# Re-timing of the opening weight group: norm-factor broadcast, parameter and conv-B state turns, and the PE order chain

A Trainium2 kernel in Tile, reviewed for correctness before it was run.

## The reference

~~~python
import jax, jax.numpy as jnp
from jax import lax
import numpy as np
D_MODEL = 2048
BATCH = 1
SEQ = 256
DEPTH = 1
DEC_BATCH = 8
DEC_SEQ = 8
PAST_LEN = 2048
PAGE_SIZE = 128
D_A = D_MODEL
D_B = D_MODEL
CONV_A_WIDTH = 3
CONV_B_WIDTH = 31
D_FF = ((8 * D_MODEL // 3 + 255) // 256) * 256
RMS_EPS = 1e-6
LN_EPS = 1e-5
IN_SPLITS = [D_A, 2 * D_A, 3 * D_A, 3 * D_A + D_B, 3 * D_A + 2 * D_B, 3 * D_A + 2 * D_B + D_MODEL]
N_IN = 3 * D_A + 2 * D_B + 2 * D_MODEL
kernel_name = "hybrid_shortconv_conformerconv_decode_step"
def _rmsnorm(x, g):
    xf = x.astype(jnp.float32)
    y = xf * lax.rsqrt(jnp.mean(xf * xf, axis=-1, keepdims=True) + RMS_EPS)
    return (y * g.astype(jnp.float32)).astype(x.dtype)
def _layernorm(x, g, b):
    xf = x.astype(jnp.float32)
    mu = jnp.mean(xf, axis=-1, keepdims=True)
    xc = xf - mu
    var = jnp.mean(xc * xc, axis=-1, keepdims=True)
    y = xc * lax.rsqrt(var + LN_EPS) * g.astype(jnp.float32) + b.astype(jnp.float32)
    return y.astype(x.dtype)
def _causal_depthwise(x, buf, w):
    width, ch = w.shape
    xp = jnp.concatenate([buf.astype(x.dtype), x], axis=1)
    y = lax.conv_general_dilated(
        xp, w.astype(x.dtype)[:, None, :], window_strides=(1,), padding='VALID',
        dimension_numbers=('NWC', 'WIO', 'NWC'), feature_group_count=ch)
    return y, xp[:, xp.shape[1] - (width - 1):]
def _layer(x, buf_a, buf_b, norm_mix_g, w_in, conv_a_w, w_out_a, conv_b_w, conv_b_bias,
           ln_b_g, ln_b_b, w_out_b, w_o, norm_ffn_g, w_gate, w_up, w_down):
    h = _rmsnorm(x, norm_mix_g)
    proj = jnp.einsum('btd,dn->btn', h, w_in)
    b_a, c_a, v_a, glu_a, glu_b, gate_a, gate_b = jnp.split(proj, IN_SPLITS, axis=-1)
    conv_a, new_a = _causal_depthwise(c_a * v_a, buf_a, conv_a_w)
    y_a = jnp.einsum('btc,cd->btd', b_a * conv_a, w_out_a)
    u = glu_a * jax.nn.sigmoid(glu_b)
    conv_b, new_b = _causal_depthwise(u, buf_b, conv_b_w)
    z = jax.nn.silu(_layernorm(conv_b + conv_b_bias, ln_b_g, ln_b_b))
    y_b = jnp.einsum('btc,cd->btd', z, w_out_b)
    merged = jax.nn.sigmoid(gate_a) * y_a + jax.nn.sigmoid(gate_b) * y_b
    x = x + jnp.einsum('btd,de->bte', merged, w_o)
    h2 = _rmsnorm(x, norm_ffn_g)
    ff = jax.nn.silu(jnp.einsum('btd,df->btf', h2, w_gate)) * jnp.einsum('btd,df->btf', h2, w_up)
    x = x + jnp.einsum('btf,fd->btd', ff, w_down)
    return x, new_a, new_b
def setup_inputs(seed: int = 0) -> dict:
    key = jax.random.key(seed)
    ks = jax.random.split(key, 20)
    f32 = jnp.float32
    nrm = lambda k, shape, scale: jax.random.normal(k, shape, f32) * scale
    return {
        "x_prompt": nrm(ks[0], (BATCH, SEQ, D_MODEL), 1.0),
        "x_sample": nrm(ks[1], (DEC_BATCH, DEC_SEQ, D_MODEL), 1.0),
        "state_conv_a": nrm(ks[2], (DEPTH, DEC_BATCH, CONV_A_WIDTH - 1, D_A), 0.5),
        "state_conv_b": nrm(ks[3], (DEPTH, DEC_BATCH, CONV_B_WIDTH - 1, D_B), 0.5),
        "norm_mix_g": 1.0 + nrm(ks[4], (DEPTH, D_MODEL), 0.02),
        "w_in": nrm(ks[5], (DEPTH, D_MODEL, N_IN), D_MODEL ** -0.5),
        "conv_a_w": nrm(ks[6], (DEPTH, CONV_A_WIDTH, D_A), CONV_A_WIDTH ** -0.5),
        "w_out_a": nrm(ks[7], (DEPTH, D_A, D_MODEL), D_A ** -0.5),
        "conv_b_w": nrm(ks[8], (DEPTH, CONV_B_WIDTH, D_B), CONV_B_WIDTH ** -0.5),
        "conv_b_bias": nrm(ks[9], (DEPTH, D_B), 0.02),
        "ln_b_g": 1.0 + nrm(ks[10], (DEPTH, D_B), 0.02),
        "ln_b_b": nrm(ks[11], (DEPTH, D_B), 0.02),
        "w_out_b": nrm(ks[12], (DEPTH, D_B, D_MODEL), D_B ** -0.5),
        "w_o": nrm(ks[13], (DEPTH, D_MODEL, D_MODEL), D_MODEL ** -0.5),
        "norm_ffn_g": 1.0 + nrm(ks[14], (DEPTH, D_MODEL), 0.02),
        "w_gate": nrm(ks[15], (DEPTH, D_MODEL, D_FF), D_MODEL ** -0.5),
        "w_up": nrm(ks[16], (DEPTH, D_MODEL, D_FF), D_MODEL ** -0.5),
        "w_down": nrm(ks[17], (DEPTH, D_FF, D_MODEL), D_FF ** -0.5),
        "final_norm_g": 1.0 + nrm(ks[18], (D_MODEL,), 0.02),
    }
def reference(x_prompt, x_sample, state_conv_a, state_conv_b, norm_mix_g, w_in, conv_a_w, w_out_a,
              conv_b_w, conv_b_bias, ln_b_g, ln_b_b, w_out_b, w_o, norm_ffn_g, w_gate, w_up, w_down,
              final_norm_g):
    xp, xs = x_prompt, x_sample
    pa, pb, sa, sb = [], [], [], []
    for l in range(DEPTH):
        params = (norm_mix_g[l], w_in[l], conv_a_w[l], w_out_a[l], conv_b_w[l], conv_b_bias[l],
                  ln_b_g[l], ln_b_b[l], w_out_b[l], w_o[l], norm_ffn_g[l], w_gate[l], w_up[l], w_down[l])
        zero_a = jnp.zeros((xp.shape[0], CONV_A_WIDTH - 1, D_A), xp.dtype)
        zero_b = jnp.zeros((xp.shape[0], CONV_B_WIDTH - 1, D_B), xp.dtype)
        xp, na, nb = _layer(xp, zero_a, zero_b, *params)
        pa.append(na)
        pb.append(nb)
        xs, ma, mb = _layer(xs, state_conv_a[l], state_conv_b[l], *params)
        sa.append(ma)
        sb.append(mb)
    y_prompt = _rmsnorm(xp, final_norm_g)
    y_sample = _rmsnorm(xs, final_norm_g)
    return (y_prompt, y_sample, jnp.stack(pa), jnp.stack(pb), jnp.stack(sa), jnp.stack(sb))
_drawn_inputs = setup_inputs
def setup_inputs(seed=0):
    import zlib
    import numpy as np
    out = dict(_drawn_inputs(seed))
    spreads = {}
    factors = {'conv_b_bias': 4.284,
     'ln_b_g': 7.909,
     'ln_b_b': 8.0,
     'norm_ffn_g': 4.273,
     'final_norm_g': 2.845}
    for name, (base, spread) in spreads.items():
        noise = np.random.default_rng([zlib.crc32(name.encode()), seed]).standard_normal(out[name].shape)
        drawn = base * np.exp(spread * noise) if base else spread * noise
        out[name] = __import__('jax').numpy.asarray(drawn.astype(out[name].dtype))
    for name, factor in factors.items():
        out[name] = (out[name] * factor).astype(out[name].dtype)
    return out
~~~

## The kernel before

This version passed the check below.

~~~python
from contextlib import ExitStack
import concourse.bass as bass
import concourse.tile as tile
from concourse import mybir
from concourse.masks import make_identity
from concourse._compat import with_exitstack
F32 = mybir.dt.float32
F32R = mybir.dt.float32r
I32 = mybir.dt.int32
AF = mybir.ActivationFunctionType
ALU = mybir.AluOpType
PSUM = bass.MemoryType.PSUM
P = 128
D = 2048
NC = D // P
T = 320
TP = 256
SB, SS = 8, 8
TS = SB * SS
WA, WB = 3, 31
DFF = 5632
NF = DFF // P
RMS_EPS = 1e-6
LN_EPS = 1e-5
KP = 4
NB = 256
RAW_BUFS = 5
SPL_BUFS = 3
SLOTS = 100
DMA_AHEAD = 4
SPL_AHEAD = 2
@with_exitstack
def trunk_kernel(ctx: ExitStack, tc: tile.TileContext, a):
    nc = tc.nc
    ve, ac, te = nc.vector, nc.scalar, nc.tensor
    const = ctx.enter_context(tc.tile_pool(name="const", bufs=1))
    io = ctx.enter_context(tc.tile_pool(name="io", bufs=1))
    wp = ctx.enter_context(tc.tile_pool(name="wp", bufs=SPL_BUFS))
    cp = ctx.enter_context(tc.tile_pool(name="cp", bufs=SLOTS))
    sm = ctx.enter_context(tc.tile_pool(name="sm", bufs=1))
    ps_acc = ctx.enter_context(tc.tile_pool(name="ps_acc", bufs=6, space=PSUM))
    ps_t = ctx.enter_context(tc.tile_pool(name="ps_t", bufs=2, space=PSUM))
    uid = [0]
    def nm(s):
        uid[0] += 1
        return f"{s}_{uid[0]}"
    def slot(s, dt=F32, shape=(P, T)):
        return cp.tile(list(shape), dt, tag="c", name=nm(s))
    def rows3(s):
        pair = io.tile([P, 2, D], F32, tag="pair", name=nm(s))
        one = io.tile([P, D], F32, tag="one", name=nm(s))
        return pair, [pair[:, 0, :], pair[:, 1, :], one]
    def pst(s, shape=(P, 512)):
        return ps_t.tile(list(shape), F32, tag="t", name=nm(s))
    xs_v = a["x_sample"].rearrange("b t d -> (b t) d")
    blk = [(0, P), (P, P), (2 * P, TS)]
    HD = D // 2
    xpair, xt = rows3("xt")
    xpv = a["x_prompt"][0].rearrange("(i p) d -> p i d", p=P)
    def load_x(c0, c1, queues):
        hs = slice(c0 * P, c1 * P)
        queues[0].dma_start(out=xpair[:, :, hs], in_=xpv[:, :, hs])
        queues[1].dma_start(out=xt[2][:TS, hs], in_=xs_v[:, hs])
    sp, aq = nc.sync, nc.scalar
    nc.gpsimd.memset(xt[2][TS:P, :], 0.0)
    load_x(0, 2, (sp, aq))
    grow = const.tile([NC, P], F32, name="grow")
    aq.dma_start(out=grow, in_=a["norm_mix_g"].rearrange("o (c p) -> (o c) p", p=P))
    idle = slot("idle", F32R)
    ve.memset(idle.bitcast(F32), 0.0)
    o = pst("spin")
    for _ in range(10):
        first = te.matmul(o[:, :T], idle[:, 0:P], idle, start=True, stop=True, skip_group_check=True).ins
    ident = const.tile([P, P], F32, name="ident")
    make_identity(nc, ident)
    ones = const.tile([P, P], F32, name="ones")
    nc.gpsimd.memset(ones, 1.0)
    warm = const.tile([P, 1], F32, name="warm")
    ac.activation(out=warm, in_=ones[:, 0:1], func=AF.Sigmoid)
    gmix = const.tile([P, NC], F32, name="gmix")
    with tc.issue_after(first):
        pp = pst("pp")
        te.transpose(out=pp[:, 0:NC], in_=grow, identity=ident[:NC, :NC])
    gm = ve.tensor_copy(out=gmix, in_=pp[:, 0:NC]).ins
    prow = const.tile([P, 5, P], F32, name="prow")
    prm = const.tile([P, 5 * P], F32, name="prm")
    def load_params():
        with tc.issue_after(last_load[0].ins):
            fetch_params()
    def fetch_params():
        r0 = 16
        for n, rows in (("norm_ffn_g", 16), ("conv_b_bias", 16), ("ln_b_g", 16), ("ln_b_b", 16)):
            nc.sync.dma_start(out=prow[r0 : r0 + rows, 0, :], in_=a[n].rearrange("o (c p) -> (o c) p", p=P))
            r0 += rows
        nc.sync.dma_start(out=prow[0:16, 0, :], in_=a["final_norm_g"].rearrange("(c p) -> c p", p=P))
        nc.sync.dma_start(out=prow[80:128, 0, :], in_=a["conv_a_w"].rearrange("o j (c p) -> (o j c) p", p=P))
        cbv = a["conv_b_w"].rearrange("o j (c p) -> (o j c) p", p=P)
        nc.sync.dma_start(out=prow[:, 1:4, :], in_=cbv[0:384].rearrange("(t q) p -> q t p", q=P))
        nc.sync.dma_start(out=prow[0:112, 4, :], in_=cbv[384:496])
    def turn_params():
        pp = pst("pp")
        for t in range(4):
            te.transpose(out=pp[:, t * P : (t + 1) * P], in_=prow[:, t, :], identity=ident)
        ve.tensor_copy(out=prm[:, 0:512], in_=pp)
        pp = pst("pp")
        te.transpose(out=pp[:, 0:112], in_=prow[0:112, 4, :], identity=ident[:112, :112])
        ve.tensor_copy(out=prm[:, 512:624], in_=pp[:, 0:112])
    def col(i):
        return prm[:, i : i + 1]
    g_mix = lambda c: gmix[:, c : c + 1]
    g_fin = lambda c: col(c)
    g_ffn = lambda c: col(16 + c)
    b_cb = lambda c: col(32 + c)
    g_ln = lambda c: col(48 + c)
    b_ln = lambda c: col(64 + c)
    w_ca = lambda j, c: col(80 + j * 16 + c)
    w_cb = lambda j, c: col(128 + j * 16 + c)
    pieces = []
    units = []
    def unit(w, n0, k0, nk, acts, post, nj=2):
        u = {"post": post, "acts": acts, "nk": nk, "nj": nj, "pieces": []}
        for k in range(0, nk, KP):
            q = {"w": w, "n0": n0, "k0": k0 + k, "ka": k, "n": min(KP, nk - k), "nb": nj * P}
            u["pieces"].append(len(pieces))
            pieces.append(q)
        units.append(u)
    def group(specs):
        us = []
        for w, n0, acts, post in specs:
            us.append({"post": post, "acts": acts, "nk": NC, "nj": 2, "pieces": []})
            units.append(us[-1])
        for k in range(0, NC, KP):
            for u, (w, n0, _, _) in zip(us, specs):
                u["pieces"].append(len(pieces))
                pieces.append({"w": w, "n0": n0, "k0": k, "ka": k, "n": KP, "nb": NB})
        return us
    nload = [0]
    after_load = {}
    last_load = [None]
    nsplit = [0]
    def load_to(i):
        while nload[0] <= min(i, len(pieces) - 1):
            q = pieces[nload[0]]
            n, nb = q["n"], q["nb"]
            r = wp.tile([P, KP, NB], F32, tag="raw", bufs=RAW_BUFS, name=nm("raw"))
            step = 2 if nload[0] == 0 else n
            for k in range(0, n, step):
                r0 = (q["k0"] + k) * P
                last_load[0] = nc.sync.dma_start(
                    out=r[:, k : k + step, :nb],
                    in_=q["w"][r0 : r0 + step * P, q["n0"] : q["n0"] + nb].rearrange("(k p) n -> p k n", p=P),
                )
                if (nload[0], k) in after_load:
                    after_load[nload[0], k]()
            q["raw"] = r
            nload[0] += 1
    def split_to(i):
        while nsplit[0] <= min(i, len(pieces) - 1):
            q = pieces[nsplit[0]]
            load_to(nsplit[0])
            n, nb = q["n"], q["nb"]
            h = wp.tile([P, KP, NB], F32R, tag="whi", name=nm("whi"))
            l = wp.tile([P, KP, NB], F32R, tag="wlo", name=nm("wlo"))
            q["hi"], q["lo"] = h, l
            if nsplit[0]:
                split(q, 0, n)
            nsplit[0] += 1
    def split(q, k0, k1):
        ks, nb = slice(k0, k1), q["nb"]
        ac.copy(out=q["hi"][:, ks, :nb], in_=q["raw"][:, ks, :nb])
        ve.tensor_tensor(
            out=q["lo"][:, ks, :nb], in0=q["raw"][:, ks, :nb], in1=q["hi"][:, ks, :nb].bitcast(F32), op=ALU.subtract
        )
    late = []
    def flush_late():
        for f in late:
            f()
        late.clear()
    bg = []
    credit = [0.0]
    def pump(us):
        credit[0] = min(credit[0], 0.0) + us
        while bg and credit[0] > 0:
            c, f = bg.pop(0)
            f()
            credit[0] -= c
    def drain():
        pump(1e9)
        credit[0] = 0.0
    def begin(u):
        acc = [ps_acc.tile([P, 512], F32, tag="acc", name=nm("acc")) for _ in range(u["nj"])]
        hi, lo = u["acts"]()
        nk = u["nk"]
        def prod(q, k, j):
            kk = q["ka"] + k
            wh = q["hi"][:, k, j * P : (j + 1) * P]
            wl = q["lo"][:, k, j * P : (j + 1) * P]
            o = acc[j][:, :T]
            te.matmul(o, wh, hi[kk], start=(kk == 0), stop=False)
            te.matmul(o, wh, lo[kk], start=False, stop=False)
            return te.matmul(o, wl, hi[kk], start=False, stop=(kk == nk - 1)).ins
        return acc, prod
    last_mm = [first]
    def run_group(us, at):
        on = [begin(u) for u in us]
        for r in range(NC // KP):
            for m, u in enumerate(us):
                pi = u["pieces"][r]
                load_to(pi + DMA_AHEAD)
                acc, prod = on[m]
                for k in range(KP):
                    at(r, m, k)
                    if k == (2 if pi == 0 else 0):
                        with tc.issue_after(x_last["ac"]), tc.issue_after(x_last["ve"]):
                            split_to(pi + 1)
                    with tc.issue_after(last_mm[0]):
                        for j in range(2):
                            last = prod(pieces[pi], k, j)
                    last_mm[0] = last
                if r == NC // KP - 1:
                    u["post"](acc)
    def run(u, budget, pre=None, ahead=SPL_AHEAD):
        acc, prod = begin(u)
        for n, pi in enumerate(u["pieces"]):
            load_to(pi + DMA_AHEAD)
            if pre:
                pre(n)
            split_to(pi + ahead)
            q = pieces[pi]
            for k in range(q["n"]):
                for j in range(u["nj"]):
                    prod(q, k, j)
            if n == 0:
                flush_late()
            pump(budget)
        u["post"](acc)
    def hilo(val, s):
        h = slot(s + "h", F32R)
        l = slot(s + "l", F32R)
        ac.copy(out=h, in_=val)
        ve.tensor_tensor(out=l, in0=val, in1=h.bitcast(F32), op=ALU.subtract)
        return h, l
    def rsqrt(v, y, t, shape):
        s = tuple(slice(0, x) for x in shape)
        vv, yy, tt = v[s], y[s], t[s]
        ve.tensor_scalar(out=tt.bitcast(I32), in0=vv.bitcast(I32), scalar1=1, scalar2=None, op0=ALU.logical_shift_right)
        ve.tensor_scalar(
            out=yy.bitcast(I32), in0=tt.bitcast(I32), scalar1=-1.0, scalar2=float(0x5F3759DF), op0=ALU.mult, op1=ALU.add
        )
        for _ in range(3):
            ve.tensor_tensor(out=tt, in0=yy, in1=vv, op=ALU.mult)
            ve.scalar_tensor_tensor(out=tt, in0=tt, scalar=-0.5, in1=yy, op0=ALU.mult, op1=ALU.mult)
            ve.scalar_tensor_tensor(out=yy, in0=tt, scalar=1.5, in1=yy, op0=ALU.add, op1=ALU.mult)
    def csum(dst, src, c):
        if c == 0:
            ve.tensor_copy(out=dst, in_=src)
        else:
            ve.tensor_tensor(out=dst, in0=dst, in1=src, op=ALU.add)
    xs = tc.dram_tile([NC, P, T], F32, name="x_scratch")
    ss = sm.tile([P, 3], F32, name="ss")
    sq4 = sm.tile([P, 3, 4], F32, name="sq4")
    rst = sm.tile([P, 3], F32, name="rst")
    rtmp = sm.tile([P, 3], F32, name="rtmp")
    rb = sm.tile([P, T], F32, name="rb")
    xc = [None] * NC
    x_last = {}
    r_hi, r_lo = [None] * NC, [None] * NC
    h_hi, h_lo = [None] * NC, [None] * NC
    def x_chunk(c):
        px = pst("px")
        with tc.issue_after(last_mm[0]):
            for i, (t0, _) in enumerate(blk):
                last_mm[0] = te.transpose(
                    out=px[:, t0 : t0 + P], in_=xt[i][:, c * P : (c + 1) * P], identity=ident
                ).ins
        r_hi[c] = slot("rh", F32R)
        r_lo[c] = slot("rl", F32R)
        x_last["ac"] = ac.activation(out=r_hi[c], in_=px[:, :T], func=AF.Copy, scale=g_mix(c)).ins
        x_last["ve"] = ve.scalar_tensor_tensor(
            out=r_lo[c], in0=px[:, :T], scalar=g_mix(c), in1=r_hi[c].bitcast(F32), op0=ALU.mult, op1=ALU.subtract
        ).ins
        xc[c] = slot("xc")
        if c % 2:
            ve.tensor_copy(out=xc[c], in_=px[:, :T])
        else:
            ac.copy(out=xc[c], in_=px[:, :T])
    def x_squares(q):
        with tc.issue_after(x_last["ve"]), tc.issue_after(x_last["ac"]):
            for i in range(3):
                v = xt[i][:, q * 4 * P : (q + 1) * 4 * P]
                if i == 1:
                    ve.scalar_tensor_tensor(
                        out=v, in0=v, scalar=1.0, in1=v, op0=ALU.mult, op1=ALU.mult, accum_out=sq4[:, i, q : q + 1]
                    )
                else:
                    ac.activation(out=v, in_=v, func=AF.Square, accum_out=sq4[:, i, q : q + 1])
    def x_factor():
        ve.tensor_reduce(out=ss, in_=sq4, axis=mybir.AxisListType.X, op=ALU.add)
        ve.tensor_scalar(out=ss, in0=ss, scalar1=1.0 / D, scalar2=RMS_EPS, op0=ALU.mult, op1=ALU.add)
        rsqrt(ss, rst, rtmp, (P, 3))
        rps = pst("rps")
        for i, (t0, n) in enumerate(blk):
            dg = slot("dg", shape=(P, P))
            ve.tensor_scalar(out=dg[:n, :n], in0=ident[:n, :n], scalar1=rst[:n, i : i + 1], scalar2=None, op0=ALU.mult)
            te.matmul(rps[:, t0 : t0 + n], ones[:n, :], dg[:n, :n], start=(i == 0), stop=(i == 2), skip_group_check=True)
        ve.tensor_copy(out=rb, in_=rps[:, :T])
    def x_norm(c):
        with tc.issue_after(last_load[0].ins):
            nc.sync.dma_start(out=xs[c], in_=xc[c])
        hr = slot("hr")
        ve.scalar_tensor_tensor(out=hr, in0=xc[c], scalar=g_mix(c), in1=rb, op0=ALU.mult, op1=ALU.mult)
        h_hi[c], h_lo[c] = hilo(hr, "h")
    acts_r = lambda: (r_hi, r_lo)
    acts_h = lambda: (h_hi, h_lo)
    lnacc = sm.tile([P, T], F32, name="lnacc")
    mid = []
    def load_states(b):
        if not mid:
            mid.extend((io.tile([P, 2, D], F32, tag="pair", name=nm("win")), io.tile([P, D], F32, tag="one", name=nm("stb"))))
        sbv = a["state_conv_b"].rearrange("o b j d -> (o b j) d").rearrange("(i r) d -> r i d", i=2)
        with tc.issue_after(last_load[0].ins):
            nc.sync.dma_start(out=stb(b)[:120], in_=sbv[:, :, b * NB : (b + 1) * NB])
    def stb(b):
        return mid[1].rearrange("p (g i n) -> p g i n", g=4, i=2)[:, b % 4]
    def states_through():
        with tc.issue_after(last_load[0].ins):
            nc.sync.dma_start(out=a["new_b_s"][0, :, 0 : WB - 1 - SS, :], in_=a["state_conv_b"][0, :, SS : WB - 1, :])
    w_in = a["w_in"][0]
    O_B, O_C, O_V, O_GA, O_GB, O_SA, O_SB = (i * D for i in range(7))
    cb = [None] * NC
    sg = {}
    ex = [None] * NC
    def conv_b_tasks(c, up, st):
        tasks = []
        win = []
        def first():
            w = mid[0][:, c % 2, : (T // SS) * 40].rearrange("p (g k) -> p g k", k=40)
            win.append(w)
            nc.gpsimd.memset(w[:, 0:4, 0:32], 0.0)
            ub = up.rearrange("p (g t) -> p g t", t=SS)
            for i in range(5):
                g0 = 4 - i
                g1 = T // SS if i == 4 else TP // SS
                ac.copy(out=w[:, g0:g1, 8 * i : 8 * i + 8], in_=ub[:, 0 : g1 - g0, :])
            ac.copy(out=w[:, TP // SS :, 2:32], in_=st)
            cb[c] = slot("cb")
            ac.activation(out=cb[c], in_=up, func=AF.Identity, scale=w_cb(WB - 1, c), bias=b_cb(c))
        def tap(j):
            o = cb[c].rearrange("p (g t) -> p g t", t=SS)
            ve.scalar_tensor_tensor(out=o, in0=win[0][:, :, j + 2 : j + 10], scalar=w_cb(j, c), in1=o, op0=ALU.mult, op1=ALU.add)
        tasks.append((0.1, first))
        for j in range(WB - 2, -1, -1):
            tasks.append((0.42, lambda j=j: tap(j)))
        tasks.append((0.4, lambda: csum(lnacc, cb[c], c)))
        return tasks
    def post_gb(b, raw):
        def f(acc):
            if 1 < b < NC // 2 - 2:
                load_states(b + 2)
            if b == 4:
                load_state_a()
            for j in range(2):
                s = slot("sg")
                if raw:
                    ve.tensor_tensor(out=s, in0=acc[j][:, :T], in1=rb, op=ALU.mult)
                    ac.activation(out=s, in_=s, func=AF.Sigmoid)
                else:
                    ac.activation(out=s, in_=acc[j][:, :T], func=AF.Sigmoid)
                sg[2 * b + j] = s
        return f
    def turn_state_b(c):
        pt = pst("sT")
        for i in range(2):
            te.transpose(
                out=pt[:, i * 120 : (i + 1) * 120], in_=stb(c // 2)[:120, i, (c % 2) * P : (c % 2 + 1) * P], identity=ident[:120, :120]
            )
        ex[c] = slot("ext", shape=(P, SB, WB - 1))
        ac.copy(out=ex[c], in_=pt[:, 0:240].rearrange("p (b j) -> p b j", b=SB))
    def post_ga(b, raw):
        def f(acc):
            if b == 0:
                turn_params()
            uo = slot("uo", shape=(WB - 1 + TS, NB))
            for j in range(2):
                c = 2 * b + j
                turn_state_b(c)
                up = slot("up")
                ve.tensor_tensor(out=up, in0=acc[j][:, :T], in1=sg.pop(c), op=ALU.mult)
                if raw:
                    ve.tensor_tensor(out=up, in0=up, in1=rb, op=ALU.mult)
                pt = pst("uT")
                te.transpose(out=pt[: WB - 1 + TS, 0:P], in_=up[:, TP - (WB - 1) : T], identity=ident)
                ac.copy(out=uo[:, j * P : (j + 1) * P], in_=pt[: WB - 1 + TS, 0:P])
                bg.extend(conv_b_tasks(c, up, ex[c]))
            cs = slice(b * NB, (b + 1) * NB)
            nc.sync.dma_start(out=a["new_b_p"][0, 0, :, cs], in_=uo[: WB - 1])
            nc.sync.dma_start(out=a["new_b_s"][0, :, WB - 1 - SS : WB - 1, cs], in_=uo[WB - 1 :])
        return f
    csb = {}
    cva = {}
    sta = {}
    sar = []
    cvg = [None]
    a_hi, a_lo = [None] * NC, [None] * NC
    SR = SB * (WA - 1)
    VG = 7
    def load_state_a():
        for h in range(2):
            rows = slot("sar", shape=(P, P))
            for c in range(NC // 2):
                nc.sync.dma_start(
                    out=rows[c * SR : (c + 1) * SR, :],
                    in_=a["state_conv_a"].rearrange("o b j d -> (o b j) d")[:, (h * NC // 2 + c) * P : (h * NC // 2 + c + 1) * P],
                )
            sar.append(rows)
    def turn_state_a():
        t = slot("sta", shape=(P, NC * SR))
        pt = pst("aT")
        for h in range(2):
            te.transpose(out=pt[:, h * P : (h + 1) * P], in_=sar[h], identity=ident)
        ac.copy(out=t, in_=pt[:, 0 : NC * SR])
        sta[0] = t
    def rows_a(c0, n):
        w = 2 * (SB + 1)
        pt = pst("vT")
        te.transpose(out=pt[: w * n, 0:P], in_=cvg[0], identity=ident)
        vo = slot("vo", shape=(w * VG, P))
        ac.copy(out=vo[: w * n, :], in_=pt[: w * n, 0:P])
        cs = slice(c0 * P, (c0 + n) * P)
        nc.sync.dma_start(out=a["new_a_p"][0, 0, :, cs].rearrange("j (c p) -> j c p", p=P), in_=vo[: 2 * n])
        nc.sync.dma_start(
            out=a["new_a_s"][0, :, :, cs].rearrange("b j (c p) -> (b j) c p", p=P), in_=vo[2 * n : w * n]
        )
    def post_c(b):
        def f(acc):
            if b == 0:
                turn_state_a()
            for j in range(2):
                s = slot("cs")
                ac.copy(out=s, in_=acc[j][:, :T])
                csb[2 * b + j] = s
        return f
    def post_v(b):
        def f(acc):
            for j in range(2):
                c = 2 * b + j
                cvp = slot("cvp")
                cve = slot("cve", shape=(P, SB, WA - 1 + SS))
                ac.copy(out=cve[:, :, 0 : WA - 1], in_=sta[0][:, c * SR : (c + 1) * SR].rearrange("p (b j) -> p b j", b=SB))
                ve.tensor_tensor(out=cvp, in0=acc[j][:, :T], in1=csb.pop(c), op=ALU.mult)
                ac.copy(out=cve[:, :, WA - 1 :], in_=cvp[:, TP:T].rearrange("p (b t) -> p b t", b=SB))
                g, cg = c - c % VG, c % VG
                ng = min(VG, NC - g)
                if cg == 0:
                    cvg[0] = slot("cvl", shape=(P, 2 * (SB + 1) * ng))
                ac.copy(
                    out=cvg[0].rearrange("p (i t c) -> p i t c", t=2, c=ng)[:, :, :, cg],
                    in_=cvp[:, TP - SS : T].rearrange("p (i t) -> p i t", t=SS)[:, :, SS - 2 :],
                )
                if cg == ng - 1:
                    rows_a(g, ng)
                o = slot("ca")
                os_ = o[:, TP:T].rearrange("p (b t) -> p b t", b=SB)
                ac.activation(out=o, in_=cvp, func=AF.Copy, scale=w_ca(2, c))
                for t in (1, 0):
                    s_ = WA - 1 - t
                    oo = o[:, s_:TP]
                    ve.scalar_tensor_tensor(out=oo, in0=cvp[:, 0 : TP - s_], scalar=w_ca(t, c), in1=oo, op0=ALU.mult, op1=ALU.add)
                    ve.scalar_tensor_tensor(out=os_, in0=cve[:, :, t : t + SS], scalar=w_ca(t, c), in1=os_, op0=ALU.mult, op1=ALU.add)
                cva[c] = o
        return f
    def post_b(b):
        def f(acc):
            for j in range(2):
                c = 2 * b + j
                v = slot("av")
                ve.tensor_tensor(out=v, in0=acc[j][:, :T], in1=cva.pop(c), op=ALU.mult)
                a_hi[c], a_lo[c] = hilo(v, "a")
        return f
    mu = rb
    lnv = sm.tile([P, T], F32, name="lnv")
    lnr = sm.tile([P, T], F32, name="lnr")
    lnt = sm.tile([P, T], F32, name="lnt")
    z_hi, z_lo = [None] * NC, [None] * NC
    def ln_tasks():
        tasks = []
        def mean():
            p = pst("mu")
            te.matmul(p[:, :T], ones, lnacc, start=True, stop=True)
            ve.tensor_scalar(out=mu, in0=p[:, :T], scalar1=1.0 / D, scalar2=None, op0=ALU.mult)
        tasks.append((0.5, mean))
        def center(c):
            ve.tensor_tensor(out=cb[c], in0=cb[c], in1=mu, op=ALU.subtract)
            q = slot("sq")
            ac.activation(out=q, in_=cb[c], func=AF.Square)
            csum(lnacc, q, c)
        for c in range(NC):
            tasks.append((0.8, lambda c=c: center(c)))
        def var():
            p = pst("var")
            te.matmul(p[:, :T], ones, lnacc, start=True, stop=True)
            ve.tensor_scalar(out=lnv, in0=p[:, :T], scalar1=1.0 / D, scalar2=LN_EPS, op0=ALU.mult, op1=ALU.add)
            rsqrt(lnv, lnr, lnt, (P, T))
        tasks.append((5.0, var))
        def norm(c):
            z = cb[c]
            ve.tensor_tensor(out=z, in0=z, in1=lnr, op=ALU.mult)
            s = slot("sz")
            ac.activation(out=s, in_=z, func=AF.Sigmoid, scale=g_ln(c), bias=b_ln(c))
            ve.tensor_scalar(out=z, in0=z, scalar1=g_ln(c), scalar2=b_ln(c), op0=ALU.mult, op1=ALU.add)
            ve.tensor_tensor(out=z, in0=z, in1=s, op=ALU.mult)
        for c in range(NC):
            tasks.append((1.1, lambda c=c: norm(c)))
        return tasks
    def zsplit(c):
        z_hi[c], z_lo[c] = hilo(cb[c], "z")
    gts = {}
    m_a = [None] * NC
    m_hi, m_lo = [None] * NC, [None] * NC
    def post_gate(b):
        def f(acc):
            for j in range(2):
                s = slot("gt")
                ac.activation(out=s, in_=acc[j][:, :T], func=AF.Sigmoid)
                gts[2 * b + j] = s
        return f
    def post_ya(b):
        def f(acc):
            for j in range(2):
                c = 2 * b + j
                m_a[c] = slot("ma")
                ve.tensor_tensor(out=m_a[c], in0=acc[j][:, :T], in1=gts.pop(c), op=ALU.mult)
        return f
    def post_yb(b):
        def f(acc):
            for j in range(2):
                c = 2 * b + j
                t = slot("mt")
                ve.tensor_tensor(out=t, in0=acc[j][:, :T], in1=gts.pop(c), op=ALU.mult)
                ve.tensor_tensor(out=t, in0=t, in1=m_a[c], op=ALU.add)
                m_hi[c], m_lo[c] = hilo(t, "m")
        return f
    x2 = [None] * NC
    g_hi, g_lo = [None] * NC, [None] * NC
    facc, rf = lnacc, lnr
    def post_o(b):
        def f(acc):
            for j in range(2):
                c = 2 * b + j
                xr = slot("xr")
                nc.sync.dma_start(out=xr, in_=xs[c])
                x2[c] = slot("x2")
                ve.tensor_tensor(out=x2[c], in0=acc[j][:, :T], in1=xr, op=ALU.add)
                h = slot("gh", F32R)
                l = slot("gl", F32R)
                ac.activation(out=h, in_=x2[c], func=AF.Copy, scale=g_ffn(c))
                ve.scalar_tensor_tensor(out=l, in0=x2[c], scalar=g_ffn(c), in1=h.bitcast(F32), op0=ALU.mult, op1=ALU.subtract)
                g_hi[c], g_lo[c] = h, l
                q = slot("sq")
                ac.activation(out=q, in_=x2[c], func=AF.Square)
                csum(facc, q, c)
        return f
    def ffn_stat():
        p = pst("fv")
        te.matmul(p[:, :T], ones, facc, start=True, stop=True)
        ve.tensor_scalar(out=lnv, in0=p[:, :T], scalar1=1.0 / D, scalar2=RMS_EPS, op0=ALU.mult, op1=ALU.add)
        rsqrt(lnv, rf, lnt, (P, T))
    f_hi, f_lo = [None] * NF, [None] * NF
    fp = {}
    def post_g(f0):
        def f(acc):
            for j in range(2):
                t = slot("ft")
                s = slot("fs")
                ve.tensor_tensor(out=t, in0=acc[j][:, :T], in1=rf, op=ALU.mult)
                ac.activation(out=s, in_=t, func=AF.Sigmoid)
                ve.tensor_tensor(out=t, in0=t, in1=s, op=ALU.mult)
                ve.tensor_tensor(out=t, in0=t, in1=rf, op=ALU.mult)
                fp[f0 + j] = t
        return f
    def post_u(f0):
        def f(acc):
            for j in range(2):
                t = fp.pop(f0 + j)
                ve.tensor_tensor(out=t, in0=acc[j][:, :T], in1=t, op=ALU.mult)
                f_hi[f0 + j], f_lo[f0 + j] = hilo(t, "f")
        return f
    def post_d1(b):
        def f(acc):
            for j in range(2):
                c = 2 * b + j
                ve.tensor_tensor(out=x2[c], in0=acc[j][:, :T], in1=x2[c], op=ALU.add)
        return f
    yt = []
    pv = []
    pv_last = [None]
    outs = [a["y_prompt"][0, 0:P], a["y_prompt"][0, P:TP], a["y_sample"].rearrange("b t d -> (b t) d")]
    def tok_sum(src, first, last):
        for i, (t0, n) in enumerate(blk):
            pv_last[0] = te.matmul(pv[0][:n, i : i + 1], src[:, t0 : t0 + n], ones[:, 0:1], start=(first and i == 0), stop=last, skip_group_check=True).ins
    def last_chunk(acc, c):
        x3 = x2[c]
        ve.tensor_tensor(out=x3, in0=acc[:, :T], in1=x3, op=ALU.add)
        xg = slot("xg")
        q = slot("sq")
        ac.activation(out=q, in_=x3, func=AF.Square)
        ve.tensor_scalar(out=xg, in0=x3, scalar1=g_fin(c), scalar2=None, op0=ALU.mult)
        return xg, q
    def post_d2(c0, n):
        def f(acc):
            if not yt:
                yt.extend(rows3("yt")[1])
            for j in range(n):
                c = c0 + j
                xg, q = last_chunk(acc[j], c)
                fin = c == NC - 1
                if fin:
                    pv.append(pst("pv"))
                    tok_sum(facc, True, False)
                    tok_sum(q, False, True)
                else:
                    csum(facc, q, c)
                if c == 0:
                    ac.activation(out=warm, in_=facc[:, 0:1], func=AF.Sqrt)
                if fin:
                    with tc.issue_after(pv_last[0]):
                        pa = to_rows(xg)
                    finish(pa)
                else:
                    late.append(lambda c=c, xg=xg: rows_out(c, xg))
        return f
    def to_rows(xg):
        pa = pst("ya")
        for i, (t0, n) in enumerate(blk):
            te.transpose(out=pa[:n, i * P : (i + 1) * P], in_=xg[:, t0 : t0 + n], identity=ident)
        return pa
    def rows_out(c, xg):
        pa = to_rows(xg)
        cs = slice(c * P, (c + 1) * P)
        ac.copy(out=yt[0][:, cs], in_=pa[:, 0:P])
        ac.copy(out=yt[1][:, cs], in_=pa[:, P : 2 * P])
        ac.copy(out=yt[2][:TS, cs], in_=pa[:TS, 2 * P : 3 * P])
    def finish(pa):
        p = pv[0]
        ve.tensor_scalar(out=ss[:, 0:2], in0=p[:, 0:2], scalar1=1.0 / D, scalar2=RMS_EPS, op0=ALU.mult, op1=ALU.add)
        ve.tensor_scalar(out=ss[:TS, 2:3], in0=p[:TS, 2:3], scalar1=1.0 / D, scalar2=RMS_EPS, op0=ALU.mult, op1=ALU.add)
        ac.activation(out=rtmp, in_=ss, func=AF.Sqrt)
        ve.reciprocal(out=rst, in_=rtmp)
        ve.tensor_tensor(out=rtmp, in0=rst, in1=rst, op=ALU.mult)
        ve.tensor_tensor(out=rtmp, in0=rtmp, in1=ss, op=ALU.mult)
        ve.tensor_scalar(out=rtmp, in0=rtmp, scalar1=-0.5, scalar2=1.5, op0=ALU.mult, op1=ALU.add)
        ve.tensor_tensor(out=rst, in0=rst, in1=rtmp, op=ALU.mult)
        for i, (_, n) in enumerate(blk):
            r = rst[:n, i : i + 1]
            for h in range(2):
                lo_, hi_ = h * HD, h * HD + HD - h * P
                md = lo_ + 640
                ve.tensor_scalar(out=yt[i][:n, lo_:md], in0=yt[i][:n, lo_:md], scalar1=r, scalar2=None, op0=ALU.mult)
                ac.activation(out=yt[i][:n, md:hi_], in_=yt[i][:n, md:hi_], func=AF.Copy, scale=r)
                if h:
                    ve.tensor_scalar(out=yt[i][:n, hi_:D], in0=pa[:n, i * P : (i + 1) * P], scalar1=r, scalar2=None, op0=ALU.mult)
                nc.sync.dma_start(out=outs[i][:, h * HD : (h + 1) * HD], in_=yt[i][:n, h * HD : (h + 1) * HD])
    wg, wu, wd = a["w_gate"][0], a["w_up"][0], a["w_down"][0]
    seq = []
    def add(w, n0, k0, nk, acts, post, budget, nj=2, **kw):
        unit(w, n0, k0, nk, acts, post, nj)
        seq.append((len(units) - 1, budget, kw))
    def mark(f):
        seq.append((f, 0, None))
    def at_start(r, m, k):
        if r == 0 and m == 0:
            if k == 0:
                x_chunk(0)
                split_to(0)
                x_chunk(1)
                with tc.issue_after(gm):
                    split(pieces[0], 0, 2)
            elif k == 1:
                x_chunk(2)
                split(pieces[0], 2, 4)
            elif k == 2:
                x_chunk(3)
        elif m and r < 3 and k % 2:
            x_chunk(4 * r + 2 * m + 2 + k // 2)
        elif m == 0 and k == 1:
            x_squares(r - 1)
        elif r == 3 and m == 0 and k == 2:
            x_squares(3)
            x_factor()
        elif r == 3 and m == 1 and k == 0:
            load_params()
            for b in range(4):
                load_states(b)
    def pre_h(base, of):
        def f(n):
            for c in range((base + n) * NC // of, (base + n + 1) * NC // of):
                x_norm(c)
        return f
    BG1, BG2, BG3 = 1.3, 1.3, 1.1
    first_units = group([
        (w_in, O_GB, acts_r, post_gb(0, True)),
        (w_in, O_GA, acts_r, post_ga(0, True)),
        (w_in, O_GB + NB, acts_r, post_gb(1, True)),
    ])
    add(w_in, O_GA + NB, 0, NC, acts_r, post_ga(1, True), 0.9, pre=pre_h(0, 12))
    add(w_in, O_GB + 2 * NB, 0, NC, acts_r, post_gb(2, True), 0.9, pre=pre_h(4, 12))
    add(w_in, O_GA + 2 * NB, 0, NC, acts_r, post_ga(2, True), 0.9, pre=pre_h(8, 12))
    for b in range(3, NC // 2):
        add(w_in, O_GB + b * NB, 0, NC, acts_h, post_gb(b, False), BG1)
        add(w_in, O_GA + b * NB, 0, NC, acts_h, post_ga(b, False), BG1)
    mark(states_through)
    for b in range(NC // 2):
        add(w_in, O_C + b * NB, 0, NC, acts_h, post_c(b), BG2)
        add(w_in, O_V + b * NB, 0, NC, acts_h, post_v(b), BG2)
        add(w_in, O_B + b * NB, 0, NC, acts_h, post_b(b), BG2)
    mark(lambda: bg.extend(ln_tasks()))
    for b in range(NC // 2):
        add(w_in, O_SA + b * NB, 0, NC, acts_h, post_gate(b), BG3)
        add(a["w_out_a"][0], b * NB, 0, NC, lambda: (a_hi, a_lo), post_ya(b), BG3)
    mark(lambda: bg.extend((0.8, lambda c=c: zsplit(c)) for c in range(NC)))
    for b in range(NC // 2):
        add(w_in, O_SB + b * NB, 0, NC, acts_h, post_gate(b), BG3)
    mark(drain)
    for b in range(NC // 2):
        add(a["w_out_b"][0], b * NB, 0, NC, lambda: (z_hi, z_lo), post_yb(b), 0)
    for b in range(NC // 2):
        add(a["w_o"][0], b * NB, 0, NC, lambda: (m_hi, m_lo), post_o(b), 0)
    mark(ffn_stat)
    HF = NF // 2
    for half in range(2):
        for b in range(HF // 2):
            f0 = half * HF + 2 * b
            add(wg, f0 * P, 0, NC, lambda: (g_hi, g_lo), post_g(f0), 0)
            add(wu, f0 * P, 0, NC, lambda: (g_hi, g_lo), post_u(f0), 0)
        acts = lambda half=half: (f_hi[half * HF : (half + 1) * HF], f_lo[half * HF : (half + 1) * HF])
        if half == 0:
            for b in range(NC // 2):
                add(wd, b * NB, 0, HF, acts, post_d1(b), 0)
        else:
            for b in range(NC // 2 - 1):
                add(wd, b * NB, HF, HF, acts, post_d2(2 * b, 2), 0)
            for c in (NC - 2, NC - 1):
                add(wd, c * P, HF, HF, acts, post_d2(c, 1), 0, nj=1)
    sps = (sp, sp)
    after_load[0, 0] = lambda: load_x(2, 4, sps)
    after_load[2, 0] = lambda: load_x(4, 8, sps)
    after_load[5, 0] = lambda: load_x(8, 12, sps)
    after_load[8, 0] = lambda: load_x(12, 16, sps)
    run_group(first_units, at_start)
    for what, budget, kw in seq:
        if callable(what):
            what()
        else:
            run(units[what], budget, **kw)
_INS = [
    "x_prompt", "x_sample", "state_conv_a", "state_conv_b", "norm_mix_g", "w_in", "conv_a_w", "w_out_a",
    "conv_b_w", "conv_b_bias", "ln_b_g", "ln_b_b", "w_out_b", "w_o", "norm_ffn_g", "w_gate", "w_up", "w_down",
    "final_norm_g",
]
_OUTS = [
    ("y_prompt", (1, TP, D)),
    ("y_sample", (SB, SS, D)),
    ("new_a_p", (1, 1, WA - 1, D)),
    ("new_b_p", (1, 1, WB - 1, D)),
    ("new_a_s", (1, SB, WA - 1, D)),
    ("new_b_s", (1, SB, WB - 1, D)),
]
def kernel(**inputs):
    import numpy as _np
    import concourse.bacc as _bacc
    import concourse.tile as _tile
    from concourse import mybir as _mybir
    from concourse.bass_utils import run_bass_kernel_spmd as _run
    nc = _bacc.Bacc("TRN2", target_bir_lowering=False, num_devices=1)
    arrays, args = {}, {}
    for name in _INS:
        x = _np.ascontiguousarray(inputs[name])
        arrays[f"in_{name}"] = x
        args[name] = nc.dram_tensor(f"in_{name}", x.shape, _mybir.dt.from_np(x.dtype), kind="ExternalInput").ap()
    for name, shape in _OUTS:
        args[name] = nc.dram_tensor(f"out_{name}", shape, F32, kind="ExternalOutput").ap()
    with _tile.TileContext(nc, schedule_with_timeline_sim=True) as tc:
        trunk_kernel(tc, args)
    r = _run(nc, [arrays], core_ids=[0])
    return tuple(r.results[0][f"out_{name}"] for name, _ in _OUTS)
~~~

## The change

The change spreads small PE jobs of the start phase to points where their inputs should already be there, so the matmul stream is not held up at unit ends. The norm factor is computed early in round 3 and broadcast later by `x_spread`. Parameter and conv-B state transposes leave `post_ga` and are placed between matmuls through `last_mm`. The first gate's post-processing moves into the second unit's last round, and the parameter loads and `load_states(0)` are issued earlier.

~~~diff
--- before.py
+++ after.py
@@ -97,15 +97,16 @@
         cbv = a["conv_b_w"].rearrange("o j (c p) -> (o j c) p", p=P)
         nc.sync.dma_start(out=prow[:, 1:4, :], in_=cbv[0:384].rearrange("(t q) p -> q t p", q=P))
         nc.sync.dma_start(out=prow[0:112, 4, :], in_=cbv[384:496])
     def turn_params():
-        pp = pst("pp")
-        for t in range(4):
-            te.transpose(out=pp[:, t * P : (t + 1) * P], in_=prow[:, t, :], identity=ident)
-        ve.tensor_copy(out=prm[:, 0:512], in_=pp)
-        pp = pst("pp")
-        te.transpose(out=pp[:, 0:112], in_=prow[0:112, 4, :], identity=ident[:112, :112])
-        ve.tensor_copy(out=prm[:, 512:624], in_=pp[:, 0:112])
+        with tc.issue_after(last_mm[0]):
+            pp = pst("pp")
+            for t in range(4):
+                te.transpose(out=pp[:, t * P : (t + 1) * P], in_=prow[:, t, :], identity=ident)
+            ve.tensor_copy(out=prm[:, 0:512], in_=pp)
+            pp = pst("pp")
+            last_mm[0] = te.transpose(out=pp[:, 0:112], in_=prow[0:112, 4, :], identity=ident[:112, :112]).ins
+            ve.tensor_copy(out=prm[:, 512:624], in_=pp[:, 0:112])
     def col(i):
         return prm[:, i : i + 1]
     g_mix = lambda c: gmix[:, c : c + 1]
     g_fin = lambda c: col(c)
@@ -216,9 +217,11 @@
                     with tc.issue_after(last_mm[0]):
                         for j in range(2):
                             last = prod(pieces[pi], k, j)
                     last_mm[0] = last
-                if r == NC // KP - 1:
+                    if r == NC // KP - 1 and m == 1 and k == 1:
+                        us[0]["post"](on[0][0])
+                if r == NC // KP - 1 and m:
                     u["post"](acc)
     def run(u, budget, pre=None, ahead=SPL_AHEAD):
         acc, prod = begin(u)
         for n, pi in enumerate(u["pieces"]):
@@ -228,9 +231,9 @@
             split_to(pi + ahead)
             q = pieces[pi]
             for k in range(q["n"]):
                 for j in range(u["nj"]):
-                    prod(q, k, j)
+                    last_mm[0] = prod(q, k, j)
             if n == 0:
                 flush_late()
             pump(budget)
         u["post"](acc)
@@ -297,13 +300,19 @@
     def x_factor():
         ve.tensor_reduce(out=ss, in_=sq4, axis=mybir.AxisListType.X, op=ALU.add)
         ve.tensor_scalar(out=ss, in0=ss, scalar1=1.0 / D, scalar2=RMS_EPS, op0=ALU.mult, op1=ALU.add)
         rsqrt(ss, rst, rtmp, (P, 3))
+    def x_spread():
         rps = pst("rps")
-        for i, (t0, n) in enumerate(blk):
-            dg = slot("dg", shape=(P, P))
-            ve.tensor_scalar(out=dg[:n, :n], in0=ident[:n, :n], scalar1=rst[:n, i : i + 1], scalar2=None, op0=ALU.mult)
-            te.matmul(rps[:, t0 : t0 + n], ones[:n, :], dg[:n, :n], start=(i == 0), stop=(i == 2), skip_group_check=True)
+        dg = []
+        for i in range(3):
+            dg.append(slot("dg", shape=(P, P)))
+            ve.tensor_scalar(out=dg[i], in0=ident, scalar1=rst[:, i : i + 1], scalar2=None, op0=ALU.mult)
+        with tc.issue_after(last_mm[0]):
+            for i, (t0, n) in enumerate(blk):
+                last_mm[0] = te.matmul(
+                    rps[:, t0 : t0 + n], ones, dg[i][:, :n], start=(i == 0), stop=(i == 2), skip_group_check=True
+                ).ins
         ve.tensor_copy(out=rb, in_=rps[:, :T])
     def x_norm(c):
         with tc.issue_after(last_load[0].ins):
             nc.sync.dma_start(out=xs[c], in_=xc[c])
@@ -329,9 +338,9 @@
     O_B, O_C, O_V, O_GA, O_GB, O_SA, O_SB = (i * D for i in range(7))
     cb = [None] * NC
     sg = {}
     ex = [None] * NC
-    def conv_b_tasks(c, up, st):
+    def conv_b_tasks(c, up):
         tasks = []
         win = []
         def first():
             w = mid[0][:, c % 2, : (T // SS) * 40].rearrange("p (g k) -> p g k", k=40)
@@ -341,9 +350,9 @@
             for i in range(5):
                 g0 = 4 - i
                 g1 = T // SS if i == 4 else TP // SS
                 ac.copy(out=w[:, g0:g1, 8 * i : 8 * i + 8], in_=ub[:, 0 : g1 - g0, :])
-            ac.copy(out=w[:, TP // SS :, 2:32], in_=st)
+            ac.copy(out=w[:, TP // SS :, 2:32], in_=ex[c])
             cb[c] = slot("cb")
             ac.activation(out=cb[c], in_=up, func=AF.Identity, scale=w_cb(WB - 1, c), bias=b_cb(c))
         def tap(j):
             o = cb[c].rearrange("p (g t) -> p g t", t=SS)
@@ -369,30 +378,28 @@
                 sg[2 * b + j] = s
         return f
     def turn_state_b(c):
         pt = pst("sT")
-        for i in range(2):
-            te.transpose(
-                out=pt[:, i * 120 : (i + 1) * 120], in_=stb(c // 2)[:120, i, (c % 2) * P : (c % 2 + 1) * P], identity=ident[:120, :120]
-            )
+        with tc.issue_after(last_mm[0]):
+            for i in range(2):
+                last_mm[0] = te.transpose(
+                    out=pt[:, i * 120 : (i + 1) * 120], in_=stb(c // 2)[:120, i, (c % 2) * P : (c % 2 + 1) * P], identity=ident[:120, :120]
+                ).ins
         ex[c] = slot("ext", shape=(P, SB, WB - 1))
         ac.copy(out=ex[c], in_=pt[:, 0:240].rearrange("p (b j) -> p b j", b=SB))
     def post_ga(b, raw):
         def f(acc):
-            if b == 0:
-                turn_params()
             uo = slot("uo", shape=(WB - 1 + TS, NB))
             for j in range(2):
                 c = 2 * b + j
-                turn_state_b(c)
                 up = slot("up")
                 ve.tensor_tensor(out=up, in0=acc[j][:, :T], in1=sg.pop(c), op=ALU.mult)
                 if raw:
                     ve.tensor_tensor(out=up, in0=up, in1=rb, op=ALU.mult)
                 pt = pst("uT")
                 te.transpose(out=pt[: WB - 1 + TS, 0:P], in_=up[:, TP - (WB - 1) : T], identity=ident)
                 ac.copy(out=uo[:, j * P : (j + 1) * P], in_=pt[: WB - 1 + TS, 0:P])
-                bg.extend(conv_b_tasks(c, up, ex[c]))
+                bg.extend(conv_b_tasks(c, up))
             cs = slice(b * NB, (b + 1) * NB)
             nc.sync.dma_start(out=a["new_b_p"][0, 0, :, cs], in_=uo[: WB - 1])
             nc.sync.dma_start(out=a["new_b_s"][0, :, WB - 1 - SS : WB - 1, cs], in_=uo[WB - 1 :])
         return f
@@ -681,34 +688,51 @@
             elif k == 2:
                 x_chunk(3)
         elif m and r < 3 and k % 2:
             x_chunk(4 * r + 2 * m + 2 + k // 2)
-        elif m == 0 and k == 1:
+        elif r < 3 and m == 0 and k == 1:
             x_squares(r - 1)
-        elif r == 3 and m == 0 and k == 2:
+        elif (r, m, k) == (2, 1, 0):
+            x_squares(2)
+        elif (r, m, k) == (3, 0, 0):
             x_squares(3)
             x_factor()
-        elif r == 3 and m == 1 and k == 0:
+        elif (r, m, k) == (2, 2, 0):
             load_params()
-            for b in range(4):
-                load_states(b)
+            load_states(0)
+        elif (r, m, k) == (3, 1, 0):
+            x_spread()
+            load_states(1)
+        elif (r, m, k) == (3, 2, 0):
+            turn_params()
+            load_states(2)
+            load_states(3)
+        elif r == 3 and m == 2 and k > 1:
+            turn_state_b(k - 2)
     def pre_h(base, of):
         def f(n):
             for c in range((base + n) * NC // of, (base + n + 1) * NC // of):
                 x_norm(c)
+        return f
+    def pre_s(b, more=None):
+        def f(n):
+            if more:
+                more(n)
+            if n % 2:
+                turn_state_b(2 * b + n // 2)
         return f
     BG1, BG2, BG3 = 1.3, 1.3, 1.1
     first_units = group([
         (w_in, O_GB, acts_r, post_gb(0, True)),
         (w_in, O_GA, acts_r, post_ga(0, True)),
         (w_in, O_GB + NB, acts_r, post_gb(1, True)),
     ])
-    add(w_in, O_GA + NB, 0, NC, acts_r, post_ga(1, True), 0.9, pre=pre_h(0, 12))
+    add(w_in, O_GA + NB, 0, NC, acts_r, post_ga(1, True), 0.9, pre=pre_s(1, pre_h(0, 12)))
     add(w_in, O_GB + 2 * NB, 0, NC, acts_r, post_gb(2, True), 0.9, pre=pre_h(4, 12))
-    add(w_in, O_GA + 2 * NB, 0, NC, acts_r, post_ga(2, True), 0.9, pre=pre_h(8, 12))
+    add(w_in, O_GA + 2 * NB, 0, NC, acts_r, post_ga(2, True), 0.9, pre=pre_s(2, pre_h(8, 12)))
     for b in range(3, NC // 2):
         add(w_in, O_GB + b * NB, 0, NC, acts_h, post_gb(b, False), BG1)
-        add(w_in, O_GA + b * NB, 0, NC, acts_h, post_ga(b, False), BG1)
+        add(w_in, O_GA + b * NB, 0, NC, acts_h, post_ga(b, False), BG1, pre=pre_s(b))
     mark(states_through)
     for b in range(NC // 2):
         add(w_in, O_C + b * NB, 0, NC, acts_h, post_c(b), BG2)
         add(w_in, O_V + b * NB, 0, NC, acts_h, post_v(b), BG2)
~~~

## The check

The check is the build for the chip, then a run in the instruction-level simulator with its race detector on. The run must end, and the outputs must be finite and agree with the reference within bounds. The ways it can end:

A. it passes
B. a data race: two accesses to the same memory (SBUF, PSUM or DRAM) that nothing orders, a PSUM bank conflict among them
C. a semaphore race: a wait that different increments can meet, or an increment or clear that is not ordered with a wait and can change what the wait sees
D. deadlock or hang: instructions wait on each other for ever, whether the build finds the cycle, the simulator stops, or the run times out
E. NaN or inf turns up in an output or on the way
F. wrong values: finite, but they differ from the reference by more than the check allows
G. a read of memory that was never written or still holds another tile's data, or an access out of bounds
H. the build refuses the kernel: no space, an operand or instruction that the hardware rules do not allow, or a check of the builder such as low-precision accumulation
I. the chip stops the program with an error

## The review, before the run

**Slot of `mid[1]` (tag "one", bufs=1).** This place deserves the least trust. `load_states(0)` is now traced at (r,m,k) = (2,2,0). `x_chunk(14)` at (2,2,1), `x_chunk(15)` at (2,2,3) and `x_squares(3)` at (3,0,0) still use `xt[2]`, which holds the only slot.
- The slot is taken at the first write, and the release of `xt[2]` depends on all its accessors. The state DMA therefore waits until `x_squares(3)` has finished.
- A deadlock would need `x_squares(3)` to depend on that DMA. Its ancestors are the chunk transposes, the matmuls of pieces 7 and 8, and the x loads hooked after piece 8.
- At pi=8 `load_to(12)` has already been traced, so all twelve group weights come before the state DMA. Even a stalled SP queue leaves those ancestors free to run.
- The first reader of `stb(0)` is `turn_state_b(0)` at (3,2,2). No cycle exists.

**Order of posts in the group.**
- `x_spread` is traced at (3,1,0). `us[0]["post"](on[0][0])` follows at (3,1,1), so `rb` is written before `post_gb(0)` reads it. GB0's accumulation ended at (3,0,3).
- `post_ga(0)` comes after (3,1,3) and pops `sg[0]` and `sg[1]`, which are set by then.
- `if r == NC // KP - 1 and m:` stops unit 0 from being posted twice.

**Late values.** `post_ga(0)` now precedes `turn_params` and `turn_state_b(0..1)`. The conv tasks only enter `bg`, and `run_group` never pumps. `prm` and `ex[c]` are read inside `first()`, after the group, so both are set.

**ps_t, two banks.** First writes run px15, rps, uT0, uT1, pp, pp, sT0, sT1. Each tile is evacuated before the second tile after it is written. The uT transposes need GA0's accumulator, `sg` and `rb`, and nothing from (3,2,*). The first `pp` waits for the release of uT0, and `mm(3,2,0)` waits for the last `pp` transpose. PE may stall, but every edge points forward.

**ps_acc, six banks.** GA1 reuses GB0's pair, whose last read is at (3,1,1).

**x_spread numerics.**
- `dg[i]` now spans 128 partitions. For i=2, rows 64–127 of `xt[2]` were zeroed by `nc.gpsimd.memset(xt[2][TS:P, :], 0.0)`. Their `ss` is 1e-6 and `rst` is about 1000, which is finite.
- `dg[2][:, :64]` has zeros in those rows because `ident` is zero there, so the column sums are unchanged.
- Only i=0 has `start=True`. By the Trainium skill's PSUM page, that clears the bits of the whole bank, and the later disjoint columns then overwrite. This is as before.

**Squares.** q=0 at (1,0,1), q=1 at (2,0,1), q=2 at (2,1,0) and q=3 at (3,0,0). Each follows its four chunks: 8–11 end in round 1 and 12–15 in round 2. All four `sq4` columns exist before `x_factor`.

**State coverage.** `pre_s(b)` at n=1 and n=3 gives c = 2b and 2b+1 for b=1..7, and the group does c = 0 and 1. `load_states(b + 2)` in `post_gb(b)` overwrites slot b%4 only after its earlier states were turned. For example, b=4 replaces b=0 after GB2.

**Slots of tag "c" (100).** `ex` lives up to one unit longer. Near the end of GA2 the count is 32 r + 32 h + 2 sg + 3 up + 5 ex + 1 cb, plus a few temporaries, or about 80. The later peak (h, a, cb, ma, near 98) is unchanged.

**PE chain.** `prod` returns `.ins`, so `last_mm[0] = prod(q, k, j)` is valid. `issue_after` acts only on PE instructions here. Copies keep their tracked dependencies.

**Prow and DMA.** The parameter loads target a const tile and finish before the transposes through Tile's own waits. No new DRAM overlap appears.

Chances: A 87%, B 2%, C 1%, D 4%, E 1%, F 1%, G 2%, H 2%, I 0%.
Forecast: A

## The result

The version passed the check. It also gave the right result on a Trainium2 chip.

## An earlier try

An earlier version of this change read memory that it had not written, or went out of bounds:

~~~text
RuntimeError: Attempt to read data for sbuf tensor rb_118 (id: 20) accessed memory that's uninitialized
~~~

From that version to this one:

~~~diff
--- before.py
+++ after.py
@@ -218,7 +218,9 @@
                         for j in range(2):
                             last = prod(pieces[pi], k, j)
                     last_mm[0] = last
-                if r == NC // KP - 1:
+                    if r == NC // KP - 1 and m == 1 and k == 1:
+                        us[0]["post"](on[0][0])
+                if r == NC // KP - 1 and m:
                     u["post"](acc)
     def run(u, budget, pre=None, ahead=SPL_AHEAD):
         acc, prod = begin(u)
@@ -687,15 +689,17 @@
                 x_chunk(3)
         elif m and r < 3 and k % 2:
             x_chunk(4 * r + 2 * m + 2 + k // 2)
-        elif m == 0 and k == 1:
+        elif r < 3 and m == 0 and k == 1:
             x_squares(r - 1)
-        elif r == 3 and m == 0 and k == 2:
+        elif (r, m, k) == (2, 1, 0):
+            x_squares(2)
+        elif (r, m, k) == (3, 0, 0):
             x_squares(3)
             x_factor()
         elif (r, m, k) == (2, 2, 0):
             load_params()
             load_states(0)
-        elif (r, m, k) == (3, 1, 1):
+        elif (r, m, k) == (3, 1, 0):
             x_spread()
             load_states(1)
         elif (r, m, k) == (3, 2, 0):
~~~

## Which parts matter

Each of these was run through the same check:

- the change without its part at lines 101 to 220 (from `pp = pst("pp")`) of the kernel before: read memory that it had not written, or went out of bounds ("RuntimeError: Attempt to read data for sbuf tensor rb_118 (id: 20) accessed memory that's uninitialized")

## Why

**The norm factor `rb`.** This is the place the runs decide.

- Tile orders accesses by the order in which the code issues them. A read of `rb` written earlier in the code than its first fill is not held back for that fill.
- `post_gb(0, True)` reads it in `ve.tensor_tensor(out=s, in0=acc[j][:, :T], in1=rb, op=ALU.mult)`. Its first fill is `ve.tensor_copy(out=rb, in_=rps[:, :T])` in `x_spread`.
- Before the change, `x_factor` did that fill at (r,m,k) = (3,0,2). The post of unit 0 came after (3,0,3), so it was safe.
- The earlier try moved the fill to (3,1,1) and left the post after (3,0,3). The simulator stopped on uninitialised `rb_118`.
- The passing version has `elif (r, m, k) == (3, 1, 0):` for the fill and `if r == NC // KP - 1 and m == 1 and k == 1:` for the post. Within one trip `at(r, m, k)` comes first, then the products, then the post.
- By the same order, the moved post with the fill still at (3,1,1) would also be in order (not run).

The run without the part at lines 101 to 220 gives the same message. That part holds both the `turn_params` chain and the moved post. `turn_params` never touches `rb`, so the moved post is what matters for this error. The run does not separate the two, and shows nothing about the `turn_params` chain.

The guard `if r == NC // KP - 1 and m:` belongs to the same repair. Without `and m`, the old post would again read `rb` before its fill (not run).

**Late reads of `ex` and `prm`.** `post_ga(0)` still runs after (3,1,3), now ahead of `turn_params` at (3,2,0) and `turn_state_b` at (3,2,2) and (3,2,3). This holds because `conv_b_tasks` only queues closures, `run_group` never calls `pump`, and the copy reads `in_=ex[c]` when it is called. With the old `st` argument, `ex[0]` would have been passed as `None` (not run).

**In-place squares.** `x_squares` overwrites `xt` with its squares, so each call must follow the transposes of its four chunks. Chunks 8 to 11 end at (1,2,3), and their squares come at (2,1,0). Chunks 12 to 15 end at (2,2,3), and theirs come at (3,0,0). A call ahead of its chunks would feed finite but wrong values to the matmuls (not run).

**The `one` and `pair` slots.** In code order the state DMA at (2,2,0) stands before the last readers of `xt`, which end with `x_squares(3)` at (3,0,0). The DMA is the waiter, and `xt[2]` is the holder. The holder needs the last x load, hooked after piece 8, and the group's weights up to piece 8. By (2,2,0) `load_to(12)` has already been traced, so nothing the holder needs stands behind the DMA. The build and the run ended without a deadlock.

**Wider `dg`.** The broadcast now sums all 128 rows for the sample block. Rows 64 to 127 were zeroed by `nc.gpsimd.memset(xt[2][TS:P, :], 0.0)`, so `rst` there is about 1000. `ident` is zero in those rows for the first 64 columns, so they add zero. Without that fill, the transposes and squares would read rows 64 to 127 of `xt[2]` before anything wrote them, and a finite `rst` there could not be counted on (not run).

**State blocks.** `load_states(b + 2)`, called in `post_gb(b)`, refills block `(b + 2) % 4`. Block 0 is refilled in `post_gb(2)`, after states 0 and 1 were turned in the group. Blocks 1 to 3 are refilled in `post_gb(3)` to `post_gb(5)`, each after its earlier states were turned.

**Not settled.** No run shows the margin in the 100 `c` slots, or any gain in time.

## On a chip

The simulator pass by itself leaves real timing open. The result reports a right answer on a Trainium2 chip, which covers that for the run made. No speed figure is shown.

## The review in hindsight

The forecast of A was right. The deciding step was "`x_spread` is traced at (3,1,0). `us[0]["post"](on[0][0])` follows at (3,1,1), so `rb` is written before `post_gb(0)` reads it." The earlier try and the run with a part left out both fail exactly where that order is missing. The review also saw that `and m` stops a second post.

Its "slot b%4" is a slip: `load_states(b + 2)` in `post_gb(b)` overwrites block `(b + 2) % 4`, as its own example shows. Its ranking is a weakness. It gave the least trust to the slot of `mid[1]`, whose edges it then closed, and treated `rb` as a routine order check. It did not say that the old place of the post would now read an unwritten tile. The slot count of about 80 is an estimate that no run confirms beyond the pass.

## What to carry to other kernels

When a change delays the write of a tile, list every reader of that tile in code order and move each one that would now stand before the write. Tile builds its dependencies from that order and will not hold an earlier read for a later write. In a loop with hooks and posts, write out the (r,m,k) trip of the first write and the first read, and whether the hook runs before or after the post in that trip.
